# A change to a kernel

A Trainium2 kernel in raw Bass. Each change is traced through the code before it is run; then its result is given, and at the end why.

## The inputs

From the reference program:

~~~python
D_MODEL = 1024
BATCH = 1
SEQ = 512
DEPTH = 1
HEAD_DIM = 128
MIX_WIDTH = D_MODEL
GDN_WIDTH = MIX_WIDTH // 2
RET_WIDTH = MIX_WIDTH - GDN_WIDTH
GDN_HEADS = GDN_WIDTH // HEAD_DIM
RET_HEADS = RET_WIDTH // HEAD_DIM
SHORT_CONV = 4
FFN_CONV = 3
D_FF = ((8 * D_MODEL // 3 + 255) // 256) * 256
CHUNK = 64
RET_ROPE_BASE = 10000.0
EPS = 1e-6
IN_SPLITS = (GDN_WIDTH, GDN_WIDTH, GDN_WIDTH, GDN_WIDTH, GDN_HEADS, GDN_HEADS,
             RET_WIDTH, RET_WIDTH, RET_WIDTH, RET_WIDTH)
IN_COLS = 4 * GDN_WIDTH + 2 * GDN_HEADS + 4 * RET_WIDTH
DEPTH_2 = 2
N_ATTN_HEADS = 8
HEAD_DIM_2 = D_MODEL // 16
ATTN_DIM = N_ATTN_HEADS * HEAD_DIM_2
Q_BLOCK = 128
FORGET_BIAS_MEAN = 3.0
POOL_WINDOWS = (2, 4, 8, 16)
N_POOL_GROUPS = len(POOL_WINDOWS)
POOL_GROUP_DIM = D_MODEL // 8
POOL_DIM = N_POOL_GROUPS * POOL_GROUP_DIM
EVEN_IN_DIM = 3 * ATTN_DIM + N_ATTN_HEADS + POOL_DIM
EVEN_MIX_DIM = ATTN_DIM + POOL_DIM
CONV_DIM = D_MODEL
CONV_WIDTH = 31
D_FF_2 = 2816
def setup_inputs(seed=0):
    out = dict(first_inputs(seed))
    for name, value in second_inputs(seed + 1).items():
        if name != "x":
            out[name + "_2"] = value
    return out
def setup_inputs(seed=0):
    import zlib
    import numpy as np
    out = dict(_drawn_inputs(seed))
    spreads = {}
    factors = {'gdn_norm_w': 5.494,
     'mlp_norm_w': 3.598,
     'even_q_norm_g_2': 5.637,
     'even_k_norm_g_2': 4.501,
     'odd_dw_b_2': 3.266,
     'odd_ln_b_2': 6.625,
     'ffn_conv_b_2': 3.185}
    for name, (base, spread) in spreads.items():
        noise = np.random.default_rng([zlib.crc32(name.encode()), seed]).standard_normal(out[name].shape)
        drawn = base * np.exp(spread * noise) if base else spread * noise
        out[name] = __import__('jax').numpy.asarray(drawn.astype(out[name].dtype))
    for name, factor in factors.items():
        out[name] = (out[name] * factor).astype(out[name].dtype)
    return out
~~~

## The kernel

This version passes the check below. Parts that the changes do not touch are left out, as marked.

~~~python
from collections import namedtuple
from contextlib import ExitStack
import numpy as np
import concourse.bass as bass
from concourse import mybir
F32 = mybir.dt.float32
F32R = mybir.dt.float32r
ALU = mybir.AluOpType
ACT = mybir.ActivationFunctionType
AX = mybir.AxisListType.X
P = 128
S = 512
# ... lines 13 to 18 left out
AH, AD = 8, 64
TAPS_GDN, TAPS_FF, TAPS_DW = 4, 3, 31
# ... lines 21 to 28 left out
RING = 4
NEG = -3.0e38
# ... lines 31 to 33 left out
COLS = dict(attn_norm=DK, mlp_norm=DK, final_norm=DK, even_norm=DK, odd_norm=DK, ffn_norm0=DK, ffn_norm1=DK,
            ln_g=DK, ln_b=DK, dw_b=DK, pool_scale=len(WINDOWS), gdn_norm=1, q_norm=1, k_norm=1,
            a_log=1, ab_bias=1, b_f=1, gdn_conv=12 * TAPS_GDN, mlp_conv=2 * FC * TAPS_FF,
# ... lines 37 to 67 left out
    def give(self, sem):
        self.made[sem] = self.made.get(sem, 0) + 1
        self.newest = sem
        return sem
# ... lines 72 to 76 left out
        self.met[sem] = self.met.get(sem, 0) + k
        return self.met[sem]
def names(**members):
    return namedtuple("Names", members)(**members)
GROUPS = 33 + 2 * DK + (2 * FC + DK) + 17 + 2 * DK + (2 * FC + DK) + 3 * DK + (2 * FC + DK)
ROOT_COUNT = {0: 1, 1: 2, 3: 5, 4: 6, 5: 7}
SMALL = 2 * P
COMMON = 3 * DK * S + RAWS * BLK + 2 * RING * BLK + NCOLS + SMALL + 4 * S + DK + TB + 1
ARENA = 212800 // 4 - COMMON - 24
SEMS = """cols_ready cols_rest consts_ready mix_ready mask_ready decay_ready even_ready out_stored
 hi_ready lo_ready block_done evac eps_ready vec_step act_step
 nh_ready sq_ready nl_ready acc_done stat_done root_done rcol_done rcol_ready wfe_ready
 sqb_ready accb_done second_sum both_roots
# ... lines 90 to 96 stand in the diff
 f_for_act f_logged f_rows att_squared att_summed att_logged att_root att_scaled
 mixed_ready pooled pool_hi pool_low forget_done forget_row forget_read scores_done scored powers weights_ready turned turned_ready
 att_done att_hi att_low
 sigmoid_done conf_glu taps_done taps_used pivot_done pivot_ready
 u_chunks u_square u_squared ln_sums ln_done delta_square delta_ready variance rstd_ready ln_scaled ln_silu ln_hi ln_low""".split()
def allocate(nc, ctx):
    def sb(name, shape, dt=F32):
        return ctx.enter_context(nc.sbuf_tensor(name, shape, dt))
    consts = sb("consts", [P, SMALL])
    return names(
        res=sb("res", [P, DK, S]), nh=sb("nh", [P, DK, S], F32R), nl=sb("nl", [P, DK, S], F32R),
        raw=sb("raw", [P, RAWS, BLK]), wh=sb("wh", [P, RING, BLK], F32R), wl=sb("wl", [P, RING, BLK], F32R),
        cols=sb("cols", [P, NCOLS]), consts=consts, ones=consts[:, 0:P], ident=consts[:, P:2 * P],
        acc=sb("acc", [P, S]), r=sb("r", [P, S]), sq=sb("sq", [P, 2, S]), wfe=sb("wfe", [P, DK]), rcol=sb("rcol", [P, TB]),
        eps=sb("eps", [P, 1]),
        bank=[ctx.enter_context(nc.psum_tensor(f"bank{i}", [P, S], F32)) for i in range(8)],
        raw_ready=[ctx.enter_context(nc.semaphore(f"raw_ready{i}")) for i in range(RAWS)],
        packed=[ctx.enter_context(nc.semaphore(f"packed{i}")) for i in range(KEPT)],
        shifted=[ctx.enter_context(nc.semaphore(f"shifted{i}")) for i in range(KEPT)],
        x_ready=[ctx.enter_context(nc.semaphore(f"x_ready{i}")) for i in range(DK)],
        **{s: ctx.enter_context(nc.semaphore(s)) for s in SEMS})
# ... lines 118 to 124 left out
def tensor_program(c, m1, ff, m2, cf, e):
    n = Counts()
    bank = c.bank
    held = {}
    at = dict(piece=0, group=0)
    def mm(out, lhsT, rhs, start, stop):
        return e.matmul(out, lhsT, rhs, start=start, stop=stop, skip_group_check=True)
    def split_product(out, wh, wl, xh, xl, start, stop):
        mm(out, wh, xh, start, False)
        mm(out, wh, xl, False, False)
        return mm(out, wl, xh, False, stop)
# ... lines 136 to 144 left out
    def piece(j, xh, xl, ks, first=True, last=True, ready=None, base=0):
# ... lines 146 to 148 left out
        for i, k in enumerate(ks):
            if ready is not None:
                e.wait_ge(ready, base + k + 1)
            done = split_product(bank[j][:, :], c.wh[:, g % RING, i * P:(i + 1) * P], c.wl[:, g % RING, i * P:(i + 1) * P],
                                 xh[:, k, :], xl[:, k, :], first and i == 0, last and i == len(ks) - 1)
        done.then_inc(n.give(c.block_done), 1)
    def first_pair():
        at["piece"] += 2
        for j, k in [(0, 0), (0, 1), (1, 0), (1, 1)] + [(j, k) for k in range(2, DK) for j in range(2)]:
# ... lines 158 to 161 left out
            done = split_product(bank[j][:, :], c.wh[:, j, k * P:(k + 1) * P], c.wl[:, j, k * P:(k + 1) * P],
                                 c.nh[:, k, :], c.nl[:, k, :], k == 0, k == DK - 1)
            if k == DK - 1:
                done.then_inc(n.give(c.block_done), 1)
    def token_pieces(ready=None, base=0, between=None, fn=None):
        for w in range(RING):
# ... lines 168 to 172 left out
            for t in range(TB):
                if w == 0:
                    take(t)
                for k in (2 * w, 2 * w + 1):
                    ts, ws = slice(t * P, (t + 1) * P), slice((k % 2) * S, (k % 2 + 1) * S)
                    done = split_product(bank[t][:, :], c.nh[:, k, ts], c.nl[:, k, ts],
                                         c.wh[:, g % RING, ws], c.wl[:, g % RING, ws], k == 0, k == DK - 1)
            done.then_inc(n.give(c.block_done), 1)
            for i in (between or {}).get(w, ()):
                fn(i)
    def token_sums(i, j=7):
        vacate(j)
        e.wait_ge(c.acc_done, (DK - 1) * (i + 1))
        mm(bank[j][:, :], c.ones[:, :], c.acc[:, :], True, True).then_inc(n.give(c.stat_done), 1)
    def root_columns(j):
        for t in range(TB):
            done = mm(bank[j][:, t:t + 1], c.r[0:8, t * P:(t + 1) * P], c.ident[0:8, 0:1], True, True)
        done.then_inc(n.give(c.rcol_done), 1)
    def feed_forward(i):
# ... lines 192 to 198 left out
        for m in range(DK):
# ... lines 200 to 202 left out
            for p, (_, w) in enumerate(DOWN):
                piece(j, ff.yh, ff.yl, range(k0, k0 + w), first=p == 0, last=p == len(DOWN) - 1,
# ... lines 205 to 224 left out
    token_pieces()
    steps = [(h, j) for h in range(HEADS) for j in range(TB)]
    def ret_scores(s):
        h, j = steps[s]
        if s >= 2:
            e.wait_ge(c.ret_weighed, s - 1)
        mm(bank[2 + s % 2][:, 0:S - j * P], m1.rk[:, h, j * P:(j + 1) * P], m1.rq[:, h, j * P:S],
           True, True).then_inc(n.give(c.ret_scored), 1)
    def ret_output(s):
        h, j = steps[s]
        e.wait_ge(c.ret_weighed, s + 1)
        if j == 0 and h >= 2:
# ... lines 237 to 247 stand in the diff
        piece(j, c.nh, c.nl, range(DK))
        if 1 <= i <= 8:
            ret_output(2 * i - 2)
            ret_output(2 * i - 1)
        if i < 8:
            if i == 0:
                vacate(2)
                vacate(3)
                e.wait_ge(c.rope_done, 2 * HEADS)
            ret_scores(2 * i)
            ret_scores(2 * i + 1)
        if i == 1:
            vacate(6)
            e.wait_ge(c.decay_rows, 1)
            for t in range(TB):
                done = e.transpose(bank[6][:, t * 64:(t + 1) * 64], m1.rows[0:64, t * P:(t + 1) * P], c.ident[0:64, 0:64])
            done.then_inc(n.give(c.gcols_done), 1)
        if i == 2:
            for h in (0, 1):
                if h == 1:
                    e.wait_ge(c.gcols_ready, 1)
                mm(bank[7 - h % 2][:, :], m1.select[0:64, h * P:(h + 1) * P], m1.rows[0:64, :], True, True).then_inc(n.give(c.spread), 1)
        if i == 4:
            for h in (2, 3):
                e.wait_ge(c.spread_used, h - 1)
# ... lines 273 to 287 stand in the diff
            done = fn(h, bank[j][:, hs[h]])
        return done
    def chunk_bank(t, g):
        i = 4 * t + g
        if i >= 6:
            e.wait_ge(c.chunk_used, i - 5)
        return 2 + i % 6
# ... lines 295 to 304 stand in the diff
            four(chunk_bank(t, 2), lambda h, o: mm(o, m1.gk[:, h, cs], m1.gq[:, h, cs], True, True)).then_inc(n.give(c.chunk_ready), 1)
            if t == 0:
                e.wait_ge(c.gdn_silu, 12)
            four(chunk_bank(t, 3), lambda h, o: e.transpose(o, m1.gv[:, h, cs], c.ident[:, :])).then_inc(n.give(c.chunk_ready), 1)
        if i >= 6:
            e.wait_ge(c.chunk_used, 4 * TB)
            for t in ((0, 1) if i == 6 else (2, 3)):
                e.wait_ge(c.first_T, t + 1)
                four(2 + t, lambda h, o: e.transpose(o, m1.T[:, t, hs[h]], c.ident[:, :])).then_inc(n.give(c.flipped), 1)
    down_slices(0, m1.yrh, m1.yrl, c.ret_low, 0)
    jobs = [(lv, t) for lv in range(1, LEVELS) for t in range(TB)]
    half = P // 2
    def turn(i):
# ... lines 318 to 324 left out
        for h in range(HEADS):
            done = mm(bank[6 + i % 2][:, h * half:(h + 1) * half], m1.M[:, t, hs[h]], odd_blocks(m1.U[:, t, hs[h]], lv), True, True)
        done.then_inc(n.give(c.z_done), 1)
    def grow(i):
# ... lines 329 to 336 left out
        for h in range(HEADS):
            done = mm(bank[2 + i % 2][:, h * half:(h + 1) * half], m1.T[:, t, hs[h]], m1.Z[i % 3][:, h * half:(h + 1) * half], True, True)
        done.then_inc(n.give(c.grown), 1)
# ... lines 340 to 353 left out
    for t in range(1, TB):
        four(1 + t, lambda h, o: mm(o, m1.kbg[:, t, hs[h]], m1.U[:, t, hs[h]], True, True)).then_inc(n.give(c.nw_done), 1)
    def chunk_sum(t):
# ... lines 357 to 359 left out
        mm(bank[7][:, :], c.ones[:, :], m1.osq, True, True).then_inc(n.give(c.o_summed), 1)
    e.wait_ge(c.nw_ready, TB - 1)
    for t in range(TB):
        if t > 0:
            e.wait_ge(c.state_ready, t)
        for h in range(HEADS):
            o = bank[2][:, hs[h]]
            done = mm(o, m1.U[:, t, hs[h]], m1.vb[:, t, hs[h]], True, t == 0)
            if t > 0:
                done = mm(o, m1.nw[t][:, hs[h]], m1.state[t % 2][:, hs[h]], False, True)
        done.then_inc(n.give(c.u_done), 1)
        down_slices(t % 2, m1.yrh, m1.yrl)
        e.wait_ge(c.u_ready, t + 1)
        if t < TB - 1:
            four(3, lambda h, o: mm(o, m1.kd[:, t, hs[h]], m1.u[:, hs[h]], True, True)).then_inc(n.give(c.ds_done), 1)
        if t >= 2:
            e.wait_ge(c.o_used, t - 1)
        for h in range(HEADS):
            o = bank[4 + t % 2][:, hs[h]]
            if t > 0:
                mm(o, m1.state[t % 2][:, hs[h]], m1.qd[:, h, t * P:(t + 1) * P], True, False)
            done = mm(o, m1.u[:, hs[h]], m1.qk[:, t, hs[h]], t == 0, True)
        done.then_inc(n.give(c.o_done), 1)
# ... lines 383 to 393 left out
    def small_product(lhsT, rhs, done, read, j=7):
# ... lines 395 to 399 left out
        mm(bank[j][:, :], lhsT, rhs, True, True).then_inc(n.give(done), 1)
    def att_sum(i, j=7):
        e.wait_ge(c.att_squared, i + 1)
        small_product(m2.half_ones, m2.hsq[i % 2], c.att_summed, (c.att_logged, i + 1), j)
    def forget(h, j=7):
        e.wait_ge(c.f_rows, 1)
        small_product(m2.select[:, h * P:(h + 1) * P], m2.rows[0:AH, :], c.forget_done, (c.forget_read, h + 1), j)
# ... lines 407 to 409 left out
    def second_sum(w):
        if w == 1:
# ... lines 412 to 414 left out
            mm(bank[6][:, :], c.ones[:, :], m2.accb, True, True).then_inc(n.give(c.stat_done), 1)
# ... lines 416 to 434 left out
    def scores(s):
# ... lines 436 to 442 left out
        for q in range(2):
            lo = q * AD
            mm(bank[2 + q][:, 0:(t + 1) * P], m2.q[lo:lo + AD, p, t * P:(t + 1) * P],
               m2.k[lo:lo + AD, p, 0:(t + 1) * P], True, True).then_inc(n.give(c.scores_done), 1)
    def flip(s):
# ... lines 448 to 453 left out
        for q in range(2):
            e.wait_ge(c.weights_ready, 2 * s + q + 1)
            for j in range(t + 1):
                done = e.transpose(bank[4 + q][:, j * P:(j + 1) * P], m2.p[s % 2][q][:, j * P:(j + 1) * P], c.ident[:, :])
            done.then_inc(n.give(c.turned), 1)
    def output(s):
# ... lines 460 to 465 left out
        for j in range(t + 1):
            for q in range(2):
                lo = q * AD
                done = mm(bank[6][lo:lo + AD, t * P:(t + 1) * P], m2.v[:, j, p * P + lo:p * P + lo + AD],
                          m2.pt[s % 2][q][:, j * P:(j + 1) * P], j == 0, j == t)
        done.then_inc(n.give(c.att_done), 1)
# ... lines 472 to 498 left out
    def taps(ch):
# ... lines 500 to 506 left out
        for m in range(PACKED):
            if ch == DK - 1 and m == PACKED - 1:
                e.wait_ge(c.ln_sums, 1)
                mm(bank[6][:, :], c.ones[:, :], cf.sum1, True, False)
                e.wait_ge(c.ln_sums, 2)
                mm(bank[7][:, :], c.ones[:, :], cf.sum2, True, False)
            for j in range(4):
                at_w = (4 * m + j) * 32
                done = mm(bank[4 + q][32 * j:32 * j + 32, :], cf.packed[:, i, at_w:at_w + 32], cf.shifted[:, i, j, 4 * m:4 * m + S],
                          m == 0, m == PACKED - 1)
        done.then_inc(n.give(c.taps_done), 1)
    for ch in range(DK):
# ... lines 519 to 528 left out
        if ch == LAG + 1:
            e.wait_ge(c.taps_used, 1)
            mm(bank[6][:, :], c.ones[:, :], cf.u[:, 0, :], True, True).then_inc(n.give(c.pivot_done), 1)
# ... lines 532 to 535 left out
    mm(bank[6][:, :], c.ones[:, :], cf.u[:, DK - 1, :], False, True).then_inc(n.give(c.ln_done), 1)
    e.wait_ge(c.u_square, DK)
    mm(bank[7][:, :], c.ones[:, :], c.sq[:, (DK - 1) % 2, :], False, True).then_inc(n.give(c.ln_done), 1)
# ... lines 539 to 543 left out
    for k in range(DK):
        for step, (w, x, ready) in enumerate(((c.wh, cf.yh, c.ln_hi), (c.wl, cf.yh, c.ln_hi), (c.wh, cf.yl, c.ln_low))):
            e.wait_ge(ready, k + 1)
            for j in range(3):
                done = mm(bank[j][:, :], w[:, (g + j) % RING, k * P:(k + 1) * P], x[:, k, :],
                          k == 0 and step == 0, k == DK - 1 and step == 2)
                if k == DK - 1 and step == 2:
                    done.then_inc(n.give(c.block_done), 1)
# ... lines 552 to 556 left out
def scalar_program(c, m1, ff, m2, cf, e):
    n = Counts()
    bank = c.bank
    at = dict(feed=0, group=0)
    def act(out, in_, func, sem, **kw):
        return e.activation(out, in_, func, **kw).then_inc(n.give(sem), 1)
    def settle():
        sem, count = n.latest()
        e.wait_ge(sem, count)
# ... lines 566 to 578 left out
    def root(i):
        e.wait_ge(c.stat_done, n.due(c.stat_done))
        act(c.r[:, :], bank[7][:, :], ACT.Ln, c.act_step, bias=c.eps[:, 0:1], scale=1.0 / D)
        settle()
        act(c.r[:, :], c.r[:, :], ACT.Exp, c.root_done, scale=-0.5)
    def chunk_split(i, k):
# ... lines 585 to 587 left out
        act(c.nh[:, k, :], c.res[:, k, :], ACT.Copy, c.nh_ready, scale=col(c, name, k) if i != 2 else c.wfe[:, k:k + 1])
        if k >= 3:
            e.wait_ge(c.acc_done, (DK - 1) * i + k - 2)
        act(c.acc[:, :] if k == 0 else c.sq[:, k % 2, :], c.res[:, k, :], ACT.Square, c.sq_ready)
        if i == 2:
            if k >= 3:
                e.wait_ge(c.accb_done, k - 2)
            act(ff.accb if k == 0 else ff.sqb[k % 2], c.res[:, k, :], ACT.Square, c.sqb_ready, scale=col(c, "final_norm", k))
    def residual(i, pieces):
        if i is not None:
            e.preload_act_table_set(ROOTS)
        for k in range(DK):
            for _ in range(pieces):
                feed()
# ... lines 602 to 613 stand in the diff
        blocks = 2 * FC
        for b in range(blocks + 2):
            if b < blocks:
                feed()
                if b == 0:
                    root(i)
                group()
                if b >= 4:
                    f = (b - 4) // 2
                    if b % 2 == 0:
                        e.wait_ge(c.glu_done, glus + f + 1)
                    else:
                        e.wait_ge(c.al_ready, lows + f + 1)
                kw = dict(bias=col(c, bias, b)) if bias else {}
                act(ff.conv[:, b % 4, :], ff.pad[:, b % 3, TAPS_FF - 1:], ACT.Identity if bias else ACT.Copy, c.tap_done,
                    scale=col(c, conv, b * TAPS_FF + TAPS_FF - 1), **kw)
# ... lines 630 to 642 left out
    for k in range(DK):
# ... lines 644 to 646 left out
        act(c.nh[:, k, :], c.res[:, k, :], ACT.Copy, c.nh_ready, scale=col(c, NORMS[0], k))
# ... lines 648 to 656 left out
    for s in range(2, 9):
        feed()
        if s == 2:
            e.wait_ge(c.cols_rest, 16)
            act(m1.ea[0:HEADS, :], col(c, "a_log", parts=HEADS), ACT.Exp, c.ea_ready)
        if s == 3:
            e.wait_ge(c.rcol_done, 1)
            act(c.rcol[:, :], bank[6][:, 0:TB], ACT.Copy, c.rcol_ready)
    for w in range(RING):
        feed()
    e.wait_ge(c.gates_for_act, 1)
    act(m1.ln[0:64, :], m1.az[0:64, :], ACT.Exp, c.act_step, scale=-1.0)
    settle()
    act(m1.ln[0:64, :], m1.ln[0:64, :], ACT.Ln, c.gates_logged, bias=1.0)
    at["group"] = 13
    def silu(i):
        y = m1.g[i // HEADS][:, i % HEADS, :]
        e.wait_ge(c.gdn_conv, i + 1)
        act(y, y, ACT.Silu, c.gdn_silu)
# ... lines 676 to 685 stand in the diff
        act(m1.g[i // HEADS][:, i % HEADS, :], m1.pad[:, i % 3, TAPS_GDN - 1:TAPS_GDN - 1 + S], ACT.Copy, c.gdn_tap,
            scale=col(c, "gdn_conv", i * TAPS_GDN + TAPS_GDN - 1))
        if i == 2:
            e.wait_ge(c.gcols_done, 1)
            act(m1.gcols[:, :, :].rearrange("p t r -> p (t r)"), bank[6][:, 0:TB * 64], ACT.Copy, c.gcols_ready)
        if i in (3, 5, 7, 9):
            h = (i - 3) // 2
            e.wait_ge(c.ret_done, TB * h + TB)
            act(m1.oret[:, h, :], bank[4 + h % 2][:, :], ACT.Copy, c.ret_copied)
        if i in (4, 6):
            first = 0 if i == 4 else 2
            e.wait_ge(c.dec_ready, 2 if i == 4 else HEADS + 1)
            for t in range(TB):
                for h in (first, first + 1):
                    act(m1.M[:, t, h * P:(h + 1) * P], m1.M[:, t, h * P:(h + 1) * P], ACT.Exp, c.act_step, scale=-1.0,
                        bias=m1.gcols[:, t, 32 + h:33 + h])
            pair = m1.qk[:, :, first * P:(first + 2) * P]
            act(pair, pair, ACT.Exp, c.act_step)
        if i == 6:
            act(m1.kds[:, :, :], m1.kds[:, :, :], ACT.Exp, c.act_step)
            act(m1.kbgs[:, :, :], m1.kbgs[:, :, :], ACT.Exp, c.act_step)
            act(m1.beta[:, :, :], m1.gcols[:, :, 32:32 + HEADS], ACT.Exp, c.decayed)
        if 1 <= i <= 9:
            silu(i - 1)
        if i in (3, 5):
            for h in ((0, 1) if i == 3 else (2, 3)):
                e.wait_ge(c.spread_taken, h + 1)
                act(m1.qd[:, h, :], bank[7 - h % 2][:, :], ACT.Exp, c.spread_used)
        if i == 8:
            square_heads(m1.gk, 0)
        if i == 9:
# ... lines 717 to 729 stand in the diff
    for i in range(9):
        if i < 8:
            if i:
                feed()
            group()
        if i < HEADS:
            act(c.sq[:, i % 2, :], c.sq[:, i % 2, :], ACT.Silu, c.rg_silu)
        elif i < 8:
            act(m1.gg[:, i - HEADS, :], m1.gg[:, i - HEADS, :], ACT.Silu, c.gg_silu)
        if 1 <= i <= HEADS:
            e.wait_ge(c.ret_mix, i)
            act(m1.yrh[:, i - 1, :], c.sq[:, (i - 1) % 2, :], ACT.Copy, c.ret_hi)
# ... lines 742 to 752 left out
    for t in range(1, TB):
        e.wait_ge(c.nw_done, t)
        act(m1.nw[t], bank[1 + t][:, :], ACT.Copy, c.nw_ready, scale=-1.0)
    def o_root(t):
# ... lines 757 to 759 left out
        act(m1.ort, bank[7][:, :], ACT.Ln, c.o_logged, bias=c.eps[:, 0:1], scale=1.0 / P)
        settle()
        act(m1.ort, m1.ort, ACT.Exp, c.o_rooted, scale=-0.5)
# ... lines 763 to 783 left out
    def att_square(i):
        if i >= 2:
            e.wait_ge(c.att_scaled, i - 1)
        act(m2.hsq[i % 2], (m2.q if i % 2 else m2.k)[:, i // 2, :], ACT.Square, c.att_squared)
    def att_root(i, j=7):
        e.wait_ge(c.att_summed, i + 1)
        act(m2.hsq[i % 2], bank[j][:, :], ACT.Ln, c.att_logged, bias=c.eps[:, 0:1], scale=1.0 / AD)
        settle()
        act(m2.hsq[i % 2], m2.hsq[i % 2], ACT.Exp, c.att_root, scale=-0.5)
    def forget(h, j=7):
# ... lines 794 to 796 left out
        act(m2.nrow[:, h % 4, :], bank[j][:, :], ACT.Copy, c.forget_row, scale=-1.0)
    def pool_high(g):
        e.wait_ge(c.pooled, g + 1)
        act(m2.yph[:, g, :], bank[7][:, :], ACT.Copy, c.pool_hi, scale=col(c, "pool_scale", g))
    for w in range(RING):
        feed()
        if w == 1:
            e.wait_ge(c.stat_done, n.due(c.stat_done))
            act(m2.r1, bank[7][:, :], ACT.Ln, c.act_step, bias=c.eps[:, 0:1], scale=1.0 / D)
            settle()
            act(m2.q1, m2.r1, ACT.Exp, c.act_step, scale=-1.0)
            act(m2.r1, m2.r1, ACT.Exp, c.root_done, scale=-0.5)
            e.wait_ge(c.stat_done, n.due(c.stat_done))
            e.wait_ge(c.second_sum, 1)
            act(m2.q1, m2.q1, ACT.Ln, c.act_step, bias=c.eps[:, 0:1], scale=1.0 / D)
            settle()
            act(m2.q1, m2.q1, ACT.Exp, c.root_done, scale=-0.5)
# ... lines 814 to 817 left out
    act(m2.ln[0:AH, :], m2.az[0:AH, :], ACT.Exp, c.act_step, scale=-1.0)
    settle()
    act(m2.ln[0:AH, :], m2.ln[0:AH, :], ACT.Ln, c.f_logged, bias=1.0)
# ... lines 821 to 831 left out
    def softmax(s):
        w = (s % TB + 1) * P
        for q in range(2):
            e.wait_ge(c.scored, 2 * s + q + 1)
            act(m2.p[s % 2][q][:, 0:w], m2.s[q][:, 0:w], ACT.Exp, c.powers, scale=-1.0, bias=m2.nmax[:, q:q + 1],
# ... lines 837 to 871 left out
    for ch in range(DK):
# ... lines 873 to 879 left out
        if ch == LAG + 1:
            e.wait_ge(c.pivot_done, 1)
            act(cf.pivot, bank[6][:, :], ACT.Copy, c.pivot_ready, scale=1.0 / P)
# ... lines 883 to 891 left out
    act(cf.mr, bank[6][:, :], ACT.Square, c.delta_square, scale=1.0 / D)
    act(cf.delta, bank[6][:, :], ACT.Copy, c.delta_ready, scale=1.0 / D)
    e.wait_ge(c.variance, 1)
    act(cf.rstd, cf.rstd, ACT.Ln, c.act_step, bias=c.eps[:, 0:1])
    settle()
    act(cf.rstd, cf.rstd, ACT.Exp, c.rstd_ready, scale=-0.5)
    e.preload_act_table(ACT.Silu)
    for k in range(DK):
        e.wait_ge(c.ln_scaled, k + 1)
        act(cf.t[k % 3], cf.t[k % 3], ACT.Silu, c.ln_silu, bias=col(c, "ln_b", k), scale=col(c, "ln_g", k))
# ... lines 902 to 912 left out
def vector_program(c, m1, ff, m2, cf, e):
    n = Counts()
    bank = c.bank
    at = dict(feed=0, piece=0)
    def tt(out, a, b, op, sem):
        return e.tensor_tensor(out, a, b, op).then_inc(n.give(sem), 1)
# ... lines 919 to 922 left out
    def stt(out, a, s, b, op0, op1, sem):
        return e.scalar_tensor_tensor(out=out, in0=a, scalar=s, in1=b, op0=op0, op1=op1).then_inc(n.give(sem), 1)
    def clear(t, sem=None, value=0.0):
        e.memset(t, value).then_inc(n.give(sem or c.vec_step), 1)
    def settle():
        sem, count = n.latest()
        e.wait_ge(sem, count)
# ... lines 930 to 940 left out
    def chunk_low(i, k):
        e.wait_ge(c.nh_ready, DK * i + k + 1)
        weight = col(c, NORMS[i], k) if i != 2 else c.wfe[:, k:k + 1]
        stt(c.nl[:, k, :], c.res[:, k, :], weight, c.nh[:, k, :].bitcast(F32), ALU.mult, ALU.subtract, c.nl_ready)
# ... lines 945 to 959 left out
    def feed_forward(i, conv, last=False):
# ... lines 961 to 965 left out
        for b in range(blocks + 2):
# ... lines 967 to 975 left out
            if 1 <= b <= blocks:
# ... lines 977 to 979 left out
                stt(y, x[:, 1:1 + S], col(c, conv, p * TAPS_FF + 1), y, ALU.mult, ALU.add, c.vec_step)
                settle()
                stt(y, x[:, 0:S], col(c, conv, p * TAPS_FF), y, ALU.mult, ALU.add, c.conv_done)
# ... lines 983 to 1002 left out
    clear(c.eps[:, :], c.eps_ready, EPS)
    clear(m1.pad[:, 0:3, 0:TAPS_GDN - 1])
    e.wait_ge(c.cols_ready, 16)
    for k in range(DK):
# ... lines 1007 to 1009 left out
        stt(c.nl[:, k, :], c.res[:, k, :], col(c, NORMS[0], k), c.nh[:, k, :].bitcast(F32), ALU.mult, ALU.subtract, c.nl_ready)
# ... lines 1011 to 1050 left out
    for w in range(RING):
# ... lines 1052 to 1057 left out
        if w == 0:
            rope(7)
            settle()
            clear(m1.rows[0:64, :])
# ... lines 1062 to 1069 left out
    def convolve(i):
        x, y = m1.pad[:, i % 3, :], m1.g[i // HEADS][:, i % HEADS, :]
        e.wait_ge(c.gdn_tap, i + 1)
        for tap in (2, 1, 0):
            stt(y, x[:, tap:tap + S], col(c, "gdn_conv", i * TAPS_GDN + tap), y, ALU.mult, ALU.add,
                c.gdn_conv if tap == 0 else c.vec_step)
            if tap:
                settle()
    def chunk_of_heads(tile, h):
        return tile[:, :, h * P:(h + 1) * P]
    def decay_of(h):
        e.wait_ge(c.spread, h + 1)
        src = bank[7 - h % 2].rearrange("p (t s) -> p t s", s=P)
        gc = m1.gcols[:, :, h:h + 1]
        tt(m1.d, src, gc.to_broadcast([P, TB, P]), ALU.subtract, c.vec_step)
        tt(m1.kds[:, :, h:h + 1], src[:, :, P - 1:P], gc, ALU.subtract, c.spread_taken)
        settle()
# ... lines 1087 to 1098 stand in the diff
            e.wait_ge(c.gdn_conv, i - 2)
        scaled(m1.pad[:, i % 3, TAPS_GDN - 1:TAPS_GDN - 1 + S], i % 2 if i else 6)
        feed()
        if i == 0:
            e.wait_ge(c.gates_logged, 1)
            e.wait_ge(c.ea_ready, 1)
            a, b = slice(0, HEADS), slice(32, 32 + HEADS)
            ts(m1.az[a, :], m1.z[a, :], 0.0, ALU.max, c.vec_step)
            ts(m1.az[b, :], m1.z[b, :], 0.0, ALU.min, c.vec_step)
            settle()
            tt(m1.az[a, :], m1.az[a, :], m1.ln[a, :], ALU.add, c.vec_step)
            tt(m1.rows[b, :], m1.az[b, :], m1.ln[b, :], ALU.subtract, c.vec_step)
            settle()
            ts(m1.az[a, :], m1.az[a, :], m1.ea[a, :], ALU.mult, c.vec_step, -1.0, ALU.mult)
            settle()
            for t in range(TB):
                cs = slice(t * P, (t + 1) * P)
                e.tensor_tensor_scan(m1.rows[a, cs], c.ones[a, :], m1.az[a, cs], 0.0, ALU.mult, ALU.add).then_inc(
# ... lines 1117 to 1121 left out
        if i in (3, 5):
            e.wait_ge(c.gcols_ready, 1)
            if i == 3:
                e.wait_ge(c.mask_ready, 16)
                decay_of(0)
                settle()
                decay_of(1)
            else:
                decay_of(2)
                settle()
                decay_of(3)
                tt(m1.kbgs[:, :, :], m1.gcols[:, :, 0:HEADS], m1.gcols[:, :, 32:32 + HEADS], ALU.add, c.dec_ready)
        if i == 7:
            e.wait_ge(c.decayed, 1)
            ts(m1.cd[:, :, :], m1.qd[:, :, :].rearrange("p h (t s) -> p t h s", s=P)[:, :, :, P - 1], 1.0, ALU.mult, c.vec_step)
        if i >= 1:
            convolve(i - 1)
        if i == 11:
# ... lines 1140 to 1145 stand in the diff
    def chunk(t):
        def src(g):
            e.wait_ge(c.chunk_ready, 4 * t + g + 1)
            return bank[2 + (4 * t + g) % 6]
        b = heads_view(src(0)[:, :])
        tt(heads_view(m1.kbg[:, t, :]), b, over_tokens(m1.kbgs[:, t, :]), ALU.mult, c.vec_step)
        tt(heads_view(m1.kd[:, t, :]), b, over_tokens(m1.kds[:, t, :]), ALU.mult, c.chunk_used)
        tt(m1.M[:, t, :], src(1)[:, :], m1.M[:, t, :], ALU.mult, c.chunk_used)
        tt(m1.qk[:, t, :], src(2)[:, :], m1.qk[:, t, :], ALU.mult, c.chunk_used)
        tt(heads_view(m1.vb[:, t, :]), heads_view(src(3)[:, :]), over_tokens(m1.beta[:, t, :]), ALU.mult, c.chunk_used)
    def first_inverse(t):
        tt(heads_view(m1.T[:, t, :]), heads_view(m1.M[:, t, :]), m1.level0.unsqueeze(1).to_broadcast([P, HEADS, P]), ALU.mult, c.vec_step)
        settle()
        tt(heads_view(m1.T[:, t, :]), ident, heads_view(m1.T[:, t, :]), ALU.subtract, c.first_T)
    def ret_low(h):
        e.wait_ge(c.ret_hi, h + 1)
        tt(m1.yrl[:, h, :], c.sq[:, h % 2, :], m1.yrh[:, h, :].bitcast(F32), ALU.subtract, c.ret_low)
    for i in range(9):
        if i < 8:
            arrive()
            if i < HEADS:
                if i >= 2:
                    ret_low(i - 2)
                    settle()
                scaled(c.sq[:, i % 2, :], i % 2)
            else:
                scaled(m1.gg[:, i - HEADS, :], i % 2)
            if i == 0:
                for q in range(4, 12):
                    head_scale(q)
                settle()
            feed()
        if 1 <= i <= TB:
            e.wait_ge(c.rg_silu, i)
            if i == 1:
                e.wait_ge(c.head_scaled, 12)
            tt(c.sq[:, (i - 1) % 2, :], c.sq[:, (i - 1) % 2, :], m1.oret[:, i - 1, :], ALU.mult, c.ret_mix)
            chunk(i - 1)
        if i == TB:
            ret_low(2)
        if i == TB + 1:
            ret_low(3)
            settle()
            e.wait_ge(c.mask_ready, 32)
            first_inverse(0)
            first_inverse(1)
        if i == TB + 2:
            first_inverse(2)
            first_inverse(3)
            for h in range(HEADS):
                tt(m1.qd[:, h, :], m1.qd[:, h, :], m1.gq[:, h, :], ALU.mult, c.vec_step)
# ... lines 1197 to 1218 left out
    def o_mix(t):
# ... lines 1220 to 1222 left out
        stt(m1.o[t % 2], bank[4 + t % 2][:, :], col(c, "gdn_norm"), m1.ort, ALU.mult, ALU.mult, c.o_used)
        settle()
        tt(heads_view(m1.o[t % 2]), heads_view(m1.o[t % 2]), m1.gg[:, :, t * P:(t + 1) * P], ALU.mult, c.o_mix)
    def o_low(t):
        e.wait_ge(c.o_hi, t + 1)
        cs = slice(t * P, (t + 1) * P)
# ... lines 1229 to 1273 left out
    def rest(chunks):
        for k in chunks:
            stt(c.res[:, k, :], c.res[:, k, :], col(c, "final_norm", k), m2.r1, ALU.mult, ALU.mult, c.vec_step)
    def att_scale(i):
        e.wait_ge(c.att_root, i + 1)
        x = (m2.q if i % 2 else m2.k)[:, i // 2, :]
        stt(x, x, m2.qs[:, 0:1] if i % 2 else col(c, "k_norm"), m2.hsq[i % 2], ALU.mult, ALU.mult, c.att_scaled)
    def forget(h, j=7):
        e.wait_ge(c.forget_row, h + 1)
        stt(heads_view(m2.ndiag[:, h % 4, :]), heads_view(bank[j][:, :]), -1.0,
            m2.causal.unsqueeze(1).to_broadcast([P, TB, P]), ALU.mult, ALU.add, c.forget_read)
    def pool(g):
# ... lines 1286 to 1295 left out
        stt(m2.mixed, x[:, 16:], 1.0 / window, u, ALU.mult, ALU.subtract, c.vec_step)
        settle()
        tt(m2.mixed[:, 0:16], x[:, 16:32], m2.count[:, g * 16:(g + 1) * 16], ALU.mult, c.vec_step)
        settle()
        tt(m2.mixed[:, 0:16], m2.mixed[:, 0:16], u[:, 0:16], ALU.subtract, c.mixed_ready)
    def pool_low(g):
        e.wait_ge(c.pool_hi, g + 1)
        stt(m2.ypl[:, g, :], bank[7][:, :], col(c, "pool_scale", g), m2.yph[:, g, :].bitcast(F32),
# ... lines 1304 to 1326 left out
    ts(m2.qs[:, :], col(c, "q_norm"), float(AD) ** -0.5, ALU.mult, c.vec_step)
# ... lines 1328 to 1342 left out
    e.tensor_tensor_scan(m2.rows[0:AH, :], m2.unit[0:AH, :], z, 0.0, ALU.mult, ALU.add).then_inc(n.give(c.f_rows), 1)
# ... lines 1344 to 1356 left out
    def softmax(s):
        p, t = s // TB, s % TB
        lo, hi = t * P, (t + 1) * P
        for q in range(2):
# ... lines 1361 to 1364 left out
            src, out, nmax, part = bank[2 + q], m2.s[q], m2.nmax[:, q:q + 1], m2.part[:, q:q + 1]
            if t:
                settle()
                lowest(out[:, 0:lo], src[:, 0:lo], m2.nrow[:, h % 4, 0:lo], -NEG, part, c.vec_step)
                settle()
            lowest(out[:, lo:hi], src[:, lo:hi], m2.ndiag[:, h % 4, lo:hi], part if t else -NEG, nmax, c.scored)
# ... lines 1371 to 1412 left out
    def last_taps(ch):
        x, y = cf.pad[:, ch % 2, :], cf.y[:, ch % KEPT, :]
        for tap in range(TAPS_DW - 1, 4 * PACKED - 1, -1):
# ... lines 1416 to 1419 left out
            else:
                stt(y, x[:, tap:tap + S], w, y, ALU.mult, ALU.add, c.vec_step)
# ... lines 1422 to 1479 left out
    stt(cf.rstd, bank[7][:, :], 1.0 / D, cf.mr, ALU.mult, ALU.subtract, c.variance)
# ... lines 1481 to 1507 left out
def sync_program(c, m1, m2, cf, d, out, e):
    n = Counts()
    def load(to, src, sem):
        e.dma_start(to, src).then_inc(sem, 16)
# ... lines 1512 to 1540 left out
    for s in range(3, NPIECES):
# ... lines 1542 to 1544 left out
        if s == 6:
            load(m1.masks, d["masks"], c.mask_ready)
            load(m1.decay_all, d["decay"], c.decay_ready)
        if s == 32:
            e.wait_ge(c.head_scaled, 12)
            load(m1.all_levels, d["levels"], c.mask_ready)
# ... lines 1551 to 1564 left out
def build(nc, d, out):
    with ExitStack() as ctx:
# ... lines 1567 to 1573 left out
        def slots(A, first, count=None):
            if count is None:
                return A[:, first * S:(first + 1) * S]
            return A[:, first * S:(first + count) * S].rearrange("p (k s) -> p k s", s=S)
        A = arena(ctx, "mixer1", 0, arena=([P, ARENA], F32))["arena"]
        small, at = {}, SLOTS * S
        for name, shape in dict(gcols=(TB, 64), kds=(TB, HEADS), kbgs=(TB, HEADS), beta=(TB, HEADS), cd=(TB, HEADS)).items():
            w = shape[0] * shape[1]
            small[name] = A[:, at:at + w].rearrange("p (a b) -> p a b", b=shape[1])
            at += w
        small["ea"] = A[:, at:at + 1]
        low = slots(A, 35)
        m1 = names(
            rq=slots(A, 0, 4), rk=slots(A, 4, 4), rv=slots(A, 8, 4), decay=slots(A, 12, 4), pt=slots(A, 16, 3),
# ... lines 1588 to 1599 stand in the diff
            nw=[None, slots(A, 34), slots(A, 22), slots(A, 31)], state=[slots(A, 16), slots(A, 17)], u=slots(A, 7),
            o=[slots(A, 5), slots(A, 6)], ort=slots(A, 4), osq=c.sq[:, 0, :], **small,
            **arena(ctx, "ret_low", 18 * S, yrl=([P, HEADS, S], F32R)), **arena(ctx, "ret_high", 35 * S, yrh=([P, HEADS, S], F32R)),
            **arena(ctx, "gdn_low", 23 * S, ygl=([P, HEADS, S], F32R)), **arena(ctx, "gdn_high", 43 * S, ygh=([P, HEADS, S], F32R)))
        own = arena(ctx, "ff", 0, yh=([P, FC, S], F32R), yl=([P, FC, S], F32R), pad=([P, 3, TAPS_FF - 1 + S], F32),
                    conv=([P, 4, S], F32))
        ff = names(sqb=[own["conv"][:, 0, :], own["conv"][:, 1, :]], accb=own["conv"][:, 2, :], **own)
        B = arena(ctx, "even", 0, arena=([P, ARENA], F32))["arena"]
        small, at = {}, 49 * S
        for name, w in dict(causal=P, sums=P + len(WINDOWS) * 16, qs=1, nmax=2, sum=2, rsum=2, part=2).items():
            small[name] = B[:, at:at + w]
            at += w
        assert at <= 50 * S
        def with_past(first):
            return B[:, first * S:first * S + 2 * (16 + S)].rearrange("p (k s) -> p k s", s=16 + S)
        m2 = names(
            q=slots(B, 0, 4), k=slots(B, 4, 4), v=slots(B, 8, 4), nrow=slots(B, 12, 4), ndiag=slots(B, 16, 4),
            hsq=[slots(B, 20), slots(B, 21)], q1=slots(B, 22), s=[slots(B, 22), slots(B, 23)],
            z=slots(B, 24), az=slots(B, 25), ln=slots(B, 26), unit=slots(B, 27),
            p=[[slots(B, 24), slots(B, 25)], [slots(B, 26), slots(B, 27)]], r1=slots(B, 28),
            pt=[[c.sq[:, 0, :], c.sq[:, 1, :]], [c.acc[:, :], slots(B, 28)]],
            select=B[0:AH, 29 * S:31 * S], rows=slots(B, 31), pool=with_past(33), win=with_past(37), mixed=slots(B, 48),
            wpool=B[:, 50 * S:51 * S].rearrange("p (k s) -> p k s", s=P), accb=ff.accb,
            half_ones=small["sums"][:, 0:P], count=small["sums"][:, P:], **small,
# ... lines 1624 to 1638 left out
            tensor_program(c, m1, ff, m2, cf, e)
        @block.scalar
        def _(e):
            scalar_program(c, m1, ff, m2, cf, e)
        @block.vector
        def _(e):
            vector_program(c, m1, ff, m2, cf, e)
        @block.sync
        def _(e):
            sync_program(c, m1, m2, cf, d, out, e)
def shape_constants():
    i = np.arange(P)
    out = dict(consts=np.concatenate([np.ones((P, P)), np.eye(P)], 1))
# ... lines 1652 to 1658 stand in the diff
    levels = []
    for lv in range(LEVELS):
        a, b = i[:, None] >> lv, i[None, :] >> lv
        mask = ((a >> 1) == (b >> 1)) * (a == b + 1) * 1.0
        levels.append(mask if lv == 0 else mask.T[:, (i >> lv) % 2 == 1])
    out["levels"] = np.concatenate(levels, 1)
    angle = 1.0 / (10000.0 ** np.linspace(0.0, 1.0, P // 2, dtype=np.float32).astype(np.float64))
    phase = (np.arange(S, dtype=np.float32)[None, :] * np.repeat(angle, 2).astype(np.float32)[:, None]).astype(np.float64)
    out["tables"] = np.concatenate([np.cos(phase), np.where(i % 2, 1.0, -1.0)[:, None] * np.sin(phase)], 1)
    rel = np.arange(S)[None, :] - i[:, None]
    out["decay"] = np.concatenate([np.where(rel >= 0, np.exp(rel * np.log(1.0 - 2.0 ** (-5.0 - h))), 0.0) * P ** -0.5
                                   for h in range(HEADS)], 1)
    return {k: np.ascontiguousarray(v.astype(np.float32)) for k, v in out.items()}
def lay_out(a):
    def blocks(w, order=None):
        k, m = w.shape[0] // P, w.shape[1] // P
        t = w.reshape(k, P, m, P).transpose(2, 1, 0, 3)
        return np.ascontiguousarray((t if order is None else t[order]).reshape(-1, P, k * P))
    def token_blocks(w):
        return np.ascontiguousarray(w.reshape(4, 2, P, S).transpose(0, 2, 1, 3).reshape(4, P, 2 * S))
    def narrow(parts):
        w = np.zeros((D, P), np.float32)
        for at, v in parts:
            w[:, at:at + v.shape[1]] = v
        return np.ascontiguousarray(w.reshape(DK, P, P).transpose(1, 0, 2).reshape(1, P, DK * P))
# ... lines 1684 to 1688 left out
    def padded(v):
        out = np.zeros((P, 1), np.float32)
# ... lines 1691 to 1694 left out
    gq, gk, gv, gg = (w[:, i * g:(i + 1) * g] for i in range(4))
    ab = w[:, 4 * g:4 * g + 2 * HEADS]
    rq, rk, rv, rg = (w[:, 4 * g + 2 * HEADS + i * g:4 * g + 2 * HEADS + (i + 1) * g] for i in range(4))
    d = dict(x=np.ascontiguousarray(a["x"][0].T.reshape(DK, P, S).transpose(1, 0, 2)))
    d["w_in"] = np.concatenate([blocks(rq), blocks(rk), token_blocks(rv), blocks(gk), blocks(gq), blocks(gv), blocks(rg),
# ... lines 1700 to 1702 left out
    pairs = np.arange(2 * FC).reshape(2, FC).T.reshape(-1)
# ... lines 1704 to 1714 left out
    d["even_in"] = np.concatenate([token_blocks(v)] + [part[n][i:i + 1] for n, i in EVEN_BLOCKS])
    d["f"] = narrow([(0, w[:, 3 * S:3 * S + AH])])
    d["wpool"] = np.ascontiguousarray(a["even_w_pool_2"][0].transpose(1, 0, 2))
    d["out_att"], d["out_pool"] = blocks(a["even_w_out_2"][0][:S]), blocks(a["even_w_out_2"][0][S:])
    d["pw1"] = blocks(a["odd_w_pw1_2"][0], np.arange(2 * DK).reshape(2, DK).T.reshape(-1))
    d["pw2"] = blocks(a["odd_w_pw2_2"][0])
    dw = a["odd_dw_w_2"][0][:4 * PACKED].reshape(PACKED, 4, DK, 4, 32)
    packed = np.zeros((DK, 4, 32, PACKED, 4, 32), np.float32)
    i = np.arange(32)
    packed[:, :, i, :, :, i] = dw.transpose(4, 2, 1, 0, 3)
    d["packed"] = packed.reshape(DK, P, PACKED * P)
    twice = lambda v: np.concatenate([v, v])[:, None]
    cols = dict(attn_norm=vector(a["attn_norm_w"][0]), mlp_norm=vector(a["mlp_norm_w"][0]),
# ... lines 1728 to 1735 left out
                gdn_conv=taps(a["gdn_conv_w"][0], np.array([4, 5, 6, 7, 0, 1, 2, 3, 8, 9, 10, 11])),
# ... lines 1737 to 1739 left out
    d["cols"] = np.ascontiguousarray(np.concatenate([cols[m] for m in COLS], 1))
    d.update(shape_constants())
    return d
def kernel(**inputs):
# ... lines 1744 to 1747 left out
    for name, a in lay_out({k: np.asarray(v) for k, v in inputs.items()}).items():
# ... lines 1749 to 1753 left out
    got = np.asarray(r.results[0]["out"])
    return np.ascontiguousarray(got.transpose(1, 0, 2).reshape(D, S).T)[None]
~~~

## The check

Each version is built for the chip and then run in the instruction-level simulator with its race detector on. The run must end, and the outputs must be finite and agree with the reference within bounds. A version can fail by a data race, a semaphore race, a deadlock, NaN or inf, wrong values, a read of memory that it has not written, or a refusal by the build. The simulator fills memory that was never written with NaN and refuses most reads of bytes that still belong to an earlier tile.

## Change 1, to the kernel above

~~~diff
--- before.py
+++ after.py
@@ -90,7 +90,7 @@
  tap_done conv_done silu_done glu_done ah_ready al_ready
  ea_ready gates_for_act gates_logged rope_done
  ret_scored ret_weighed ret_done ret_copied decay_rows gcols_done gcols_ready spread spread_taken spread_used dec_ready decayed
- gdn_tap gdn_conv gdn_silu head_squared head_summed head_logged head_root head_scaled
+ gdn_tap gdn_conv gdn_silu head_squared head_summed head_root head_spread head_scaled
  chunk_ready chunk_used first_T flipped first_U rg_silu gg_silu ret_mix ret_hi ret_low
  z_done z_ready grown level_done T_flipped T_ready nw_done nw_ready u_done u_ready ds_done state_ready
  o_done o_squared o_summed o_logged o_rooted o_used o_mix o_hi gdn_low
@@ -237,11 +237,22 @@
             e.wait_ge(c.ret_copied, h - 1)
         mm(bank[4 + h % 2][:, j * P:S], m1.rv[:, j, h * P:(h + 1) * P], m1.pt[:, s % 3, 0:S - j * P],
            j == 0, j == TB - 1).then_inc(n.give(c.ret_done), 1)
-    def head_sum(i):
-        e.wait_ge(c.head_squared, i + 1)
-        if i >= 6:
-            e.wait_ge(c.head_logged, i - 5)
-        mm(bank[m1.sum_bank[i % 6]][:, :], c.ones[:, :], m1.hsq[i], True, True).then_inc(n.give(c.head_summed), 1)
+    def head_sums(g):
+        e.wait_ge(c.head_squared, 4 * g + 4)
+        if g == 2:
+            e.wait_ge(c.head_root, 1)
+        for q in range(4):
+            done = mm(bank[6 + g % 2][32 * q:32 * q + 32, :], c.ones[:, 0:32], m1.hsq[4 * g + q], True, True)
+        done.then_inc(n.give(c.head_summed), 1)
+    def head_factors(g):
+        e.wait_ge(c.mask_ready, 16)
+        e.wait_ge(c.head_root, g + 1)
+        if g:
+            e.wait_ge(c.head_scaled, 4 * g)
+        for q in range(4):
+            rows = slice(32 * q, 32 * q + 32)
+            done = mm(bank[2 + q][:, :], m1.leads[rows, :], m1.hsq[4 * g][rows, :], True, True)
+        done.then_inc(n.give(c.head_spread), 1)
     for i in range(12):
         j = i % 2 if i else 6
         take(j)
@@ -273,15 +284,14 @@
                 mm(bank[7 - h % 2][:, :], m1.select[0:64, h * P:(h + 1) * P], m1.rows[0:64, :], True, True).then_inc(n.give(c.spread), 1)
         if i == 9:
             e.wait_ge(c.spread_used, HEADS)
-            for q in range(4):
-                head_sum(q)
+            head_sums(0)
         if i == 10:
             e.wait_ge(c.ret_copied, HEADS)
-            for q in range(4, 6):
-                head_sum(q)
+            head_factors(0)
+            head_sums(1)
         if i == 11:
-            for q in range(6, 12):
-                head_sum(q)
+            head_factors(1)
+            head_sums(2)
     hs = [slice(h * P, (h + 1) * P) for h in range(HEADS)]
     def four(j, fn):
         for h in range(HEADS):
@@ -295,10 +305,11 @@
     for i in range(8):
         take(i % 2)
         piece(i % 2, c.nh, c.nl, range(DK))
+        if i == 0:
+            head_factors(2)
         if 1 <= i <= TB:
             t, cs = i - 1, slice((i - 1) * P, i * P)
             if t == 0:
-                e.wait_ge(c.head_logged, 12)
                 e.wait_ge(c.head_scaled, 12)
             four(chunk_bank(t, 0), lambda h, o: e.transpose(o, m1.gk[:, h, cs], c.ident[:, :])).then_inc(n.give(c.chunk_ready), 1)
             four(chunk_bank(t, 1), lambda h, o: mm(o, m1.gk[:, h, cs], m1.gk[:, h, cs], True, True)).then_inc(n.give(c.chunk_ready), 1)
@@ -602,12 +613,6 @@
             group()
             if i is not None:
                 chunk_split(i, k)
-    def head_root(src, dst, logged, rooted, count, scale):
-        for q in range(count):
-            act(dst(q), src(q), ACT.Ln, logged, bias=c.eps[:, 0:1], scale=scale)
-        settle()
-        for q in range(count):
-            act(dst(q), dst(q), ACT.Exp, rooted, scale=-0.5)
     def feed_forward(i, conv, bias):
         taps, glus, convs = n.made.get(c.tap_done, 0), n.met.get(c.glu_done, 0), n.met.get(c.conv_done, 0)
         lows = n.met.get(c.al_ready, 0)
@@ -676,10 +681,11 @@
     def square_heads(src, first):
         for q in range(4):
             act(m1.hsq[first + q], src[:, q, :], ACT.Square, c.head_squared)
-    def roots_of(first, count, scale):
-        e.wait_ge(c.head_summed, first + count)
-        head_root(lambda q: bank[m1.sum_bank[(first + q) % 6]][:, :], lambda q: m1.hsq[first + q], c.head_logged, c.head_root,
-                  count, scale)
+    def head_roots(g, scale):
+        e.wait_ge(c.head_summed, g + 1)
+        act(m1.hsq[4 * g], bank[6 + g % 2][:, :], ACT.Ln, c.act_step, bias=c.eps[:, 0:1], scale=scale)
+        settle()
+        act(m1.hsq[4 * g], m1.hsq[4 * g], ACT.Exp, c.head_root, scale=-0.5)
     for i in range(12):
         feed()
         group()
@@ -717,13 +723,11 @@
             e.preload_act_table_set(ROOTS)
             e.wait_ge(c.ret_copied, HEADS)
             square_heads(m1.oret, 4)
+            head_roots(0, 1.0)
         if i == 10:
             square_heads(m1.gq, 8)
-            roots_of(0, 4, 1.0)
-        if i == 11:
-            roots_of(4, 2, 1.0 / P)
-    roots_of(6, 2, 1.0 / P)
-    roots_of(8, 4, 1.0)
+            head_roots(1, 1.0 / P)
+    head_roots(2, 1.0)
     feed()
     for q in (9, 10, 11):
         silu(q)
@@ -1087,12 +1091,12 @@
         tt(chunk_of_heads(m1.M, h), m1.d, m1.above.unsqueeze(1).to_broadcast([P, TB, P]), ALU.max, c.vec_step)
         tt(chunk_of_heads(m1.qk, h), m1.d, m1.below.unsqueeze(1).to_broadcast([P, TB, P]), ALU.min, c.dec_ready)
     def head_scale(i):
-        e.wait_ge(c.head_root, i + 1)
-        x = (m1.gk, m1.oret, m1.gq)[i // 4][:, i % 4, :]
+        e.wait_ge(c.head_spread, i // 4 + 1)
+        x, factors = (m1.gk, m1.oret, m1.gq)[i // 4][:, i % 4, :], bank[2 + i % 4][:, :]
         if i // 4 == 2:
-            stt(x, x, float(P) ** -0.5, m1.hsq[i], ALU.mult, ALU.mult, c.head_scaled)
+            stt(x, factors, float(P) ** -0.5, x, ALU.mult, ALU.mult, c.head_scaled)
         else:
-            tt(x, x, m1.hsq[i], ALU.mult, c.head_scaled)
+            tt(x, factors, x, ALU.mult, c.head_scaled)
     for i in range(12):
         arrive()
         if i >= 3:
@@ -1140,6 +1144,8 @@
             for q in range(4):
                 head_scale(q)
     convolve(11)
+    for q in range(4, 8):
+        head_scale(q)
     ident = c.ident.unsqueeze(1).to_broadcast([P, HEADS, P])
     def over_tokens(t):
         return t.unsqueeze(2).to_broadcast([P, HEADS, P])
@@ -1588,12 +1594,13 @@
             decay_all=A[:, 12 * S:16 * S], ropes=[slots(A, 19 + i) for i in range(4)],
             g=[slots(A, 23, 4), slots(A, 27, 4), slots(A, 31, 4)], gk=slots(A, 23, 4), gq=slots(A, 27, 4), gv=slots(A, 31, 4),
             pad=A[:, 35 * S:35 * S + 3 * (TAPS_GDN - 1 + S)].rearrange("p (k s) -> p k s", s=TAPS_GDN - 1 + S),
-            masks=A[:, 39 * S - 2 * P:39 * S], above=A[:, 39 * S - 2 * P:39 * S - P], below=A[:, 39 * S - P:39 * S],
+            masks=A[:, 39 * S - 3 * P:39 * S], leads=A[:, 39 * S - 3 * P:39 * S - 2 * P],
+            above=A[:, 39 * S - 2 * P:39 * S - P], below=A[:, 39 * S - P:39 * S],
             qd=slots(A, 39, 4), M=slots(A, 43, 4), qk=slots(A, 47, 4),
             tables=A[:, 43 * S:45 * S], cos=slots(A, 43), sin=slots(A, 44), z=slots(A, 45), az=slots(A, 46), ln=slots(A, 47),
             select=slots(A, 42),
             rows=slots(A, 22), d=c.sq[:, 0, :].rearrange("p (t s) -> p t s", s=P),
-            hsq=[slots(A, i) for i in (19, 20, 21, 22, 16, 17, 4, 5, 12, 13, 14, 15)], sum_bank=(6, 7, 2, 3, 4, 5),
+            hsq=[slots(A, i) for i in (19, 20, 21, 22, 16, 17, 4, 5, 12, 13, 14, 15)],
             oret=slots(A, 0, 4), kbg=slots(A, 4, 4), kd=slots(A, 8, 4), vb=slots(A, 12, 4), gg=slots(A, 0, 4),
             all_levels=A[:, 16 * S:17 * S], level0=A[:, 16 * S:16 * S + P], levels=A[:, 16 * S + P:17 * S],
             T=slots(A, 23, 4), U=slots(A, 27, 4), Z=[slots(A, 31 + i) for i in range(3)],
@@ -1652,7 +1659,7 @@
     out["select"] = np.concatenate([np.repeat((i == h)[:, None] * 1.0, P, 1) for h in range(HEADS)], 1)
     out["even_select"] = np.concatenate([np.repeat((i == h)[:AH, None] * 1.0, P, 1) for h in range(AH)], 1)
     out["causal"] = np.where(i[None, :] <= i[:, None], 0.0, NEG)
-    out["masks"] = np.concatenate([np.where(i[None, :] < i[:, None], 0.0, -NEG), np.where(i[None, :] >= i[:, None], 0.0, NEG)], 1)
+    out["masks"] = np.concatenate([np.repeat((i % 32 == 0)[:, None] * 1.0, P, 1), np.where(i[None, :] < i[:, None], 0.0, -NEG), np.where(i[None, :] >= i[:, None], 0.0, NEG)], 1)
     t = np.arange(16)
     count = np.concatenate([np.repeat((1.0 / np.minimum(t + 1, w))[None], P, 0) for w in WINDOWS], 1)
     out["even_sums"] = np.concatenate([(i[:, None] // AD == i[None, :] // AD) * 1.0, count], 1)
~~~

### Trace

1. Hunks in order.
 - SEMS: `head_logged` goes, `head_spread` comes.
 - Tensor: `head_sum` becomes `head_sums(g)` (banks 6, 7, 6) and `head_factors(g)` (banks 2 to 5).
 - Tensor i = 9, 10, 11: new calls of both.
 - Tensor eight-piece loop: `head_factors(2)` after piece 0; the `head_logged` wait goes.
 - Scalar: `head_root` helper removed; `head_roots(g, scale)` now increments `head_root` once per group. Calls sit at i = 9, i = 10 and after the loop.
 - Vector: `head_scale` reads `bank[2 + i % 4]` under `head_spread`.
 - Vector: a new loop `for q in range(4, 8): head_scale(q)` follows `convolve(11)`.
 - Arena: `masks` is 3P wide with `leads` first; `sum_bank` goes.
 - Constants: "masks" gains a block with ones in rows 0, 32, 64, 96.

2. Names. `head_logged` was waited on in `head_sum` and at the first chunk, both removed. `sum_bank` was used in `head_sum` and `roots_of`, both removed. No printed line still uses either.

3. `head_sums`. Each matmul has lhsT `c.ones[:, 0:32]` (K = 128, M = 32) and writes partitions 32q to 32q+31. Output start partitions 0, 32, 64, 96 are legal column tiles. Each `start=True` clears only its own quadrant of the bank, since per the Trainium skill's PSUM page the zero region is the bank times the quadrants written. After q = 3 all 128 partitions hold sums, so the scalar Ln of `bank[6 + g % 2][:, :]` reads only written data. MATMULs complete in program order, so one increment on the last covers all four.

4. Banks 6 and 7 before group 0. The spread matmuls use 7, 6, 7, 6, and `e.wait_ge(c.spread_used, HEADS)` covers the scalar reads. Scalar increments `spread_used` only after `spread_taken`, which covers the vector reads. Group 2 reuses bank 6 after `head_root` 1, and that Exp follows the Ln that read bank 6. Ordered.

5. `head_factors`. lhsT is `leads[32q:32q+32, :]` (K = 32, M = 128), rhs is `hsq[4g]` on the same rows. Row 32q of `leads` is 1 and the rest 0, so `bank[2+q]` is row 32q broadcast to all partitions: head q's root. Row tiles 0, 32, 64, 96 write four different banks, so no two row tiles share a bank.

6. Banks 2 to 5 before group 0. `ret_output(15)` at i = 8 waits for `ret_weighed` 16, which frees banks 2 and 3. `ret_copied` 4 at i = 10 frees 4 and 5.

7. `leads` memory. `pad` ends at 35S + 3·515 = 35S + 1545 words; `masks` starts at 39S − 384 = 35S + 1664. They do not meet. The load of `d["masks"]` is [128, 384], matching the view. `mask_ready` 16 is waited for before every `leads` read. `yrh` covers slots 35 to 38, but its last block follows `ret_mix` 4, later in the vector stream than the wait for `head_spread` 3.

8. Does the handshake cycle through i = 9 to 11?
 - Tensor i = 9 waits `head_squared` 4 (scalar i = 8).
 - Scalar i = 9 squares `oret` and then waits `head_summed` 1.
 - Tensor i = 10 waits `head_root` 1, writes the factors, then waits `head_squared` 8, given before scalar's `head_roots(0)`.
 - Scalar i = 10 squares `gq` and waits `head_summed` 2.
 - Vector i = 11 runs `head_scale(0..3)` on `head_spread` 1, so `head_scaled` = 4.
 - Tensor i = 11 waits `head_root` 2 and `head_scaled` 4, then `head_squared` 12.
 No cycle shows. The bodies of `feed`, `group` and `take` are left out.

9. Operands of `head_scale`: one PSUM input (`factors`) and one SBUF input (`x`), output in SBUF, fp32. A Vector instruction may take one PSUM tensor, so both forms are legal.

10. Which calls of `head_scale` exist now? Vector i = 11 runs q = 0..3. The new loop after `convolve(11)` runs q = 4..7, raising `head_scaled` to 8. The eight-piece phase still holds, outside every hunk, `if i == 0:` with `for q in range(4, 12):` and `head_scale(q)`. Could a hunk have shortened it? The offset is +4 at line 1087, the 1140 hunk adds 2 lines, and the next hunk maps 1588 to 1594, which is +6. Nothing between 1146 and 1587 changed the line count, and no hunk shows that line. So q = 4..7 run twice, 16 calls in all.

11. First trip of that phase. Vector `arrive()` meets piece 0 and `scaled(c.sq[:, 0, :], 0)` runs. Then `head_scale(4)` waits for `head_spread` ≥ 4//4 + 1 = 2, already met, and reads `bank[2]`; q = 5, 6, 7 read banks 3, 4, 5. Tensor after piece 0 runs `head_factors(2)`, which waits for `mask_ready` 16, `head_root` 3 and `head_scaled` 4·2 = 8. That 8 was reached by the earlier loop, before the repeated reads. Tensor therefore writes banks 2 to 5 with group 2 factors while vector's repeated calls may be reading them. Does anything else order them? `head_root` 3 comes from scalar after `head_summed` 3 and says nothing about vector's repeated calls. Their wait for `head_spread` 2 does not cover the third spread. This is an unordered PSUM write and read in one bank and quadrant.

12. The count then drifts. After the repeated q = 4..7, `head_scaled` is 12 although `gq` is unscaled. Tensor at i = 1 waits for only `head_scaled` 12, then transposes `gk` into `chunk_bank(0, 0)` = bank 2, while vector's `head_scale(8)` may still read bank 2. It also reads `m1.gq[:, h, cs]` for `chunk_bank(0, 2)` while vector rewrites `gq` in `head_scale(8..11)`. These are further unordered pairs, one in SBUF.

13. Values. `oret` is multiplied once by its own factors, then again by group 1 or group 2 factors depending on timing. Either way the retention output is wrong before `ret_mix`. That fault is certain too, but shows only at the output comparison.

14. Weighing. The sums, broadcasts, masks and operands hold. The stale `range(4, 12)` leaves a surplus set of bank reads that the semaphore counts do not cover. The missing ordering exists on every schedule, and the race detector should meet it in banks 2 to 5 during the run, ahead of the comparison that would show the double scaling. The forecast is a data race, with wrong values second.

Verdict before the run: it fails with a data race (chance of passing: 3 in 100).

### Result

The version failed with a data race.

~~~text
PsumBankConflict: PSUM bank conflict (core 0): DVE READ(bank2) and the earlier PE WRITE(bank2) both use PSUM bank 2, partitions 0-31, and nothing orders them: the earlier instruction is PE instruction #690 and engine DVE is only synchronized with PE instructions through #689.
Prior Instruction I-855 :  PE Matmult wait:S[head_scaled]>=8 out=[dt.float32@bank2_set:[[512, 128], [1, 512]]] in=[dt.float32@mixer1_arena_set+6144:[[26437, 32], [1, 512]], dt.float32@mixer1_arena_set+19584:[[26437, 32], [1, 128]]] start_tensor_calc=True stop_tensor_calc=True tile_size=(32, 128) tile_position=(0, 0) 
Current Instruction I-11755 : DVE TensorTensor wait:S[head_spread]>=2 out=[dt.float32@mixer1_arena_set:[[26437, 128], [1, 512]]] in=[dt.float32@bank2_set:[[512, 128], [1, 512]], dt.float32@mixer1_arena_set:[[26437, 128], [1, 512]]] op=AluOpType.mult  update:S[head_scaled]++1
~~~

## Trying a fix

Step 11 found it. The reading TensorTensor, waiting `head_spread`>=2 with output at arena offset 0 (`oret`), is the repeated `head_scale(4)`. PE #690, waiting `head_scaled`>=8 and reading offset 6144 (`hsq[8]`), is `head_factors(2)`. The stale `range(4, 12)` must start at 8.

~~~diff
--- before.py
+++ after.py
@@ -1178,5 +1178,5 @@
                 scaled(m1.gg[:, i - HEADS, :], i % 2)
             if i == 0:
-                for q in range(4, 12):
+                for q in range(8, 12):
                     head_scale(q)
                 settle()
~~~

Group 1 is then scaled once, after `convolve(11)`, and the 8 that `head_factors(2)` awaits follows the last group 1 read. The remaining calls wait for `head_spread` 3, and `head_scaled` ends at 12, as the tensor, vector and sync waits expect. Tensor reaches `head_factors(2)` without needing those calls, so no cycle shows. A second fault hidden behind the first, in a left-out `feed` or `arrive` or in the values, is the remaining risk, and a small one. Chance of passing: 90 in 100.

The patched version passed the check.

The pass confirms that `range(8, 12)` ends the reported race and that the check finds no deadlock and no wrong values behind it; the patched version was not run on a chip. The patch cures the fault: it removes surplus calls and adds no wait. It gives up no part of the change and no overlap between needed instructions. By the printed code, removing the new loop after `convolve(11)` and keeping `range(4, 12)` would also leave one call per head; that was not run. The risk named in `feed` and `arrive` rested on left-out lines.

## Why change 1 failed

The deciding rule is the message's: two engines use one PSUM bank on the same partitions and "nothing orders them". A wait for a count protects a bank only if the count is reached after every read that the next write must follow. Here the first eight calls already reach the 8 that `head_factors(2)` awaits, and the repeated reads come after it. Before the change no such pair existed: `head_scale` took its factors from `m1.hsq[i]` in SBUF, and the printed loops called it once per head.

A chip would be harmed too (not run). The code scales `oret` twice on every schedule, and the Trainium skill's PSUM page says that a TensorE write and a VectorE read at once in one bank and quadrant raise an error and mostly return wrong data.

The trace in hindsight. The forecast was right. Step 10 decided it, by finding the unchanged `for q in range(4, 12):` beside the new loop, 16 calls in all (4 + 4 + 8), and step 11 then reached the reported pair. Step 8 rested partly on the left-out bodies of `feed`, `group` and `take`, as it said. The patched version's pass settles in the simulator its doubt about a cycle, and agrees with what steps 3 to 7 say of sums, broadcasts and the `leads` bytes. The further unordered pairs of step 12 and the double scaling of step 13 were reported by no run. Both are absent from the patched version, which calls `head_scale` once per head.

To carry over. When a change moves some calls of a helper to an earlier loop, look for the old loop outside the diff and recount the calls against every semaphore that the helper raises, because a surplus call may read a buffer after the awaited count has already let its next writer pass, and may itself raise a later count too early.
